# Keeping two split weight slots across the token groups of the mixer's output projection

A Trainium2 kernel in raw Bass, reviewed for correctness before it was run.

## The reference

~~~python
import jax, jax.numpy as jnp
from jax import lax
import numpy as np
D_MODEL = 1024
BATCH = 1
SEQ = 512
DEPTH = 2
GRID_W = 64
CTX_LEN = 256
D_MIX = D_MODEL
D_FOURIER = D_MIX // 2
FOURIER_GROUPS = 8
FOURIER_GW = D_FOURIER // FOURIER_GROUPS
D_MLSTM = D_MIX - D_FOURIER
MLSTM_HEADS = 4
MLSTM_HD = D_MLSTM // MLSTM_HEADS
N_GATE = 4 * MLSTM_HEADS
D_IN = D_FOURIER + 2 * D_MLSTM + N_GATE
CONV_K = 3
CHUNK = 128
D_FF = 2816
N_MOD = 9
FFN_RES = 0.5
EPS = 1e-6
kernel_name = "hybrid_fourier_mlstm_macaron_dit"
def rmsnorm(x, w):
    xf = x.astype(jnp.float32)
    y = xf * lax.rsqrt(jnp.mean(xf * xf, axis=-1, keepdims=True) + EPS)
    return (y * w.astype(jnp.float32)).astype(x.dtype)
def _mod(m, j):
    return m[..., 3 * j, :], m[..., 3 * j + 1, :], m[..., 3 * j + 2, :]
def _pre(x, nw, shift, scale):
    return rmsnorm(x, nw) * (1 + scale) + shift
def swiglu(h, w_in_ff, w_out_ff):
    gu = h @ w_in_ff
    g, u = gu[..., :D_FF], gu[..., D_FF:]
    return (jax.nn.silu(g) * u) @ w_out_ff
def _ffn_sublayer(x, mod, j, nw_pre, nw_post, w_in_ff, w_out_ff):
    shift, scale, gate = _mod(mod, j)
    y = swiglu(_pre(x, nw_pre, shift, scale), w_in_ff, w_out_ff)
    return x + FFN_RES * gate * rmsnorm(y, nw_post)
def fourier_mix(xf, w_fmix):
    b_, s_, _ = xf.shape
    xg = xf.astype(jnp.float32).reshape(b_, s_, FOURIER_GROUPS, FOURIER_GW)
    y = jnp.fft.fft2(xg, axes=(1, 3), norm="ortho").real.astype(xf.dtype)
    y = jnp.einsum("bsgc,gcd->bsgd", y, w_fmix)
    return y.reshape(b_, s_, D_FOURIER)
def grid_conv(x, w, b):
    b_, s_, c_ = x.shape
    rows = s_ // GRID_W
    img = x.reshape(b_, rows, GRID_W, c_)
    y = lax.conv_general_dilated(img, w[:, :, None, :].astype(x.dtype), (1, 1), "SAME",
                                 dimension_numbers=("NHWC", "HWIO", "NHWC"),
                                 feature_group_count=c_)
    return y.reshape(b_, s_, c_) + b
def seq_conv(x, w, b):
    c_ = x.shape[-1]
    y = lax.conv_general_dilated(x, w[:, None, :].astype(x.dtype), (1,), "SAME",
                                 dimension_numbers=("NWC", "WIO", "NWC"),
                                 feature_group_count=c_)
    return y + b
def _split_proj(u):
    xf = u[..., :D_FOURIER]
    xm = u[..., D_FOURIER:D_FOURIER + D_MLSTM]
    z = u[..., D_FOURIER + D_MLSTM:D_FOURIER + 2 * D_MLSTM]
    g = u[..., D_FOURIER + 2 * D_MLSTM:]
    return xf, xm, z, g
def _mlstm_inputs(xm, xconv, g, w_qkv, gate_b):
    b_, s_, _ = xm.shape
    heads = lambda t: t.reshape(b_, s_, MLSTM_HEADS, MLSTM_HD)
    q = jnp.einsum("bshd,hde->bhse", heads(xconv), w_qkv[0]).astype(jnp.float32)
    k = (jnp.einsum("bshd,hde->bhse", heads(xconv), w_qkv[1]) * MLSTM_HD ** -0.5).astype(jnp.float32)
    v = jnp.einsum("bshd,hde->bhse", heads(xm), w_qkv[2]).astype(jnp.float32)
    gp = g.astype(jnp.float32) + gate_b.reshape(-1).astype(jnp.float32)
    gp = jnp.transpose(gp.reshape(b_, s_, 4, MLSTM_HEADS), (2, 0, 3, 1))
    gates = (gp[0], jax.nn.log_sigmoid(gp[1]), gp[2], jax.nn.log_sigmoid(gp[3]))
    return q, k, v, gates
def _flip(t):
    return jnp.flip(t, axis=2)
def _chunk(t):
    return t.reshape(t.shape[:2] + (t.shape[2] // CHUNK, CHUNK) + t.shape[3:])
def mlstm_states(k, v, ig, lf, state0):
    kc, vc = _chunk(k), _chunk(v)
    igc, lfc = _chunk(ig), _chunk(lf)
    b = jnp.cumsum(lfc, axis=-1)
    b_tot = b[..., -1]
    a = b_tot[..., None] - b + igc
    m_loc = jnp.max(a, axis=-1)
    w = jnp.exp(a - m_loc[..., None])
    c_loc = jnp.einsum("bhcsd,bhcse->bhcde", vc * w[..., None], kc)
    n_loc = jnp.einsum("bhcs,bhcse->bhce", w, kc)
    def step(carry, xs):
        c_st, n_st, m_st = carry
        cl, nl, ml, bt = xs
        m_new = jnp.maximum(bt + m_st, ml)
        dec = jnp.exp(bt + m_st - m_new)
        inj = jnp.exp(ml - m_new)
        c_new = dec[..., None, None] * c_st + inj[..., None, None] * cl
        n_new = dec[..., None] * n_st + inj[..., None] * nl
        return (c_new, n_new, m_new), (c_st, n_st, m_st)
    xs = (jnp.moveaxis(c_loc, 2, 0), jnp.moveaxis(n_loc, 2, 0),
          jnp.moveaxis(m_loc, 2, 0), jnp.moveaxis(b_tot, 2, 0))
    final, prev = lax.scan(step, state0, xs)
    prev = tuple(jnp.moveaxis(t, 0, 2) for t in prev)
    return prev, final
def mlstm_outputs(q, k, v, ig, lf, prev):
    c_prev, n_prev, m_prev = prev
    qc, kc, vc = _chunk(q), _chunk(k), _chunk(v)
    igc, lfc = _chunk(ig), _chunk(lf)
    b = jnp.cumsum(lfc, axis=-1)
    log_inter = b + m_prev[..., None]
    log_intra = b[..., :, None] - b[..., None, :] + igc[..., None, :]
    scan_order = jnp.tril(jnp.ones((CHUNK, CHUNK), dtype=bool))
    log_intra = jnp.where(scan_order, log_intra, -jnp.inf)
    m_t = jnp.maximum(log_inter, jnp.max(log_intra, axis=-1))
    w_intra = jnp.exp(log_intra - m_t[..., None])
    w_inter = jnp.exp(log_inter - m_t)
    s = jnp.einsum("bhctd,bhcsd->bhcts", qc, kc) * w_intra
    num = (jnp.einsum("bhcts,bhcsd->bhctd", s, vc)
           + w_inter[..., None] * jnp.einsum("bhcde,bhcte->bhctd", c_prev, qc))
    den = jnp.sum(s, axis=-1) + w_inter * jnp.einsum("bhce,bhcte->bhct", n_prev, qc)
    h = num / jnp.maximum(jnp.abs(den), jnp.exp(-m_t))[..., None]
    return h.reshape(q.shape)
def _bidir_outputs(q, k, v, gates, prev_f, prev_b):
    i_f, f_f, i_b, f_b = gates
    h_f = mlstm_outputs(q, k, v, i_f, f_f, prev_f)
    h_b = mlstm_outputs(_flip(q), _flip(k), _flip(v), _flip(i_b), _flip(f_b), prev_b)
    return h_f + _flip(h_b)
def head_norm(h, w):
    mu = jnp.mean(h, axis=-1, keepdims=True)
    var = jnp.mean(jnp.square(h - mu), axis=-1, keepdims=True)
    hn = (h - mu) * lax.rsqrt(var + EPS)
    b_, _, s_, _ = h.shape
    hn = jnp.transpose(hn, (0, 2, 1, 3)).reshape(b_, s_, D_MLSTM)
    return hn * w.astype(jnp.float32)
def _combine(xf, h_sum, z, w_fmix, hn_w, w_out):
    yf = fourier_mix(xf, w_fmix)
    ym = head_norm(h_sum, hn_w).astype(z.dtype) * jax.nn.sigmoid(z)
    return jnp.concatenate([yf, ym], axis=-1) @ w_out
def setup_inputs(seed: int = 0) -> dict:
    key = jax.random.key(seed)
    ks = jax.random.split(key, 20)
    nrm = lambda k, shape, s: jax.random.normal(k, shape, jnp.float32) * s
    forget_bias = jnp.linspace(3.0, 6.0, MLSTM_HEADS, dtype=jnp.float32)
    gb = nrm(ks[14], (DEPTH, 4, MLSTM_HEADS), 0.1)
    gb = gb + jnp.stack([jnp.zeros_like(forget_bias), forget_bias,
                         jnp.zeros_like(forget_bias), forget_bias])[None]
    return {
        "x": nrm(ks[0], (BATCH, SEQ, D_MODEL), 1.0),
        "c": nrm(ks[1], (BATCH, D_MODEL), 1.0),
        "ctx": nrm(ks[2], (BATCH, CTX_LEN, D_MODEL), 1.0),
        "c_ctx": nrm(ks[3], (D_MODEL,), 1.0),
        "w_ada": nrm(ks[4], (DEPTH, D_MODEL, N_MOD * D_MODEL), 0.5 * D_MODEL ** -0.5),
        "b_ada": nrm(ks[5], (DEPTH, N_MOD * D_MODEL), 0.02),
        "norm_w": 1.0 + nrm(ks[6], (DEPTH, 6, D_MODEL), 0.05),
        "w_ff_in": nrm(ks[7], (DEPTH, 2, D_MODEL, 2 * D_FF), D_MODEL ** -0.5),
        "w_ff_out": nrm(ks[8], (DEPTH, 2, D_FF, D_MODEL), D_FF ** -0.5),
        "w_in": nrm(ks[9], (DEPTH, D_MODEL, D_IN), D_MODEL ** -0.5),
        "w_fmix": nrm(ks[10], (DEPTH, FOURIER_GROUPS, FOURIER_GW, FOURIER_GW), FOURIER_GW ** -0.5),
        "conv_w": nrm(ks[11], (DEPTH, CONV_K, CONV_K, D_MLSTM), (CONV_K * CONV_K) ** -0.5),
        "conv_b": nrm(ks[12], (DEPTH, D_MLSTM), 0.02),
        "w_qkv": nrm(ks[13], (DEPTH, 3, MLSTM_HEADS, MLSTM_HD, MLSTM_HD), MLSTM_HD ** -0.5),
        "gate_b": gb,
        "mlstm_norm_w": 1.0 + nrm(ks[15], (DEPTH, D_MLSTM), 0.05),
        "w_out": nrm(ks[16], (DEPTH, D_MIX, D_MODEL), D_MIX ** -0.5),
    }
def reference(x, c, ctx, c_ctx, w_ada, b_ada, norm_w, w_ff_in, w_ff_out, w_in, w_fmix,
              conv_w, conv_b, w_qkv, gate_b, mlstm_norm_w, w_out):
    b_ = x.shape[0]
    xl, xc = x, ctx
    zero = (jnp.zeros((b_, MLSTM_HEADS, MLSTM_HD, MLSTM_HD), jnp.float32),
            jnp.zeros((b_, MLSTM_HEADS, MLSTM_HD), jnp.float32),
            jnp.zeros((b_, MLSTM_HEADS), jnp.float32))
    for l in range(DEPTH):
        last = l == DEPTH - 1
        nw = norm_w[l]
        mod_l = (jax.nn.silu(c) @ w_ada[l] + b_ada[l]).reshape(b_, 1, N_MOD, D_MODEL)
        mod_c = (jax.nn.silu(c_ctx) @ w_ada[l] + b_ada[l]).reshape(N_MOD, D_MODEL)
        xl = _ffn_sublayer(xl, mod_l, 0, nw[0], nw[1], w_ff_in[l, 0], w_ff_out[l, 0])
        xc = _ffn_sublayer(xc, mod_c, 0, nw[0], nw[1], w_ff_in[l, 0], w_ff_out[l, 0])
        sh_l, sc_l, g_l = _mod(mod_l, 1)
        sh_c, sc_c, g_c = _mod(mod_c, 1)
        ul = _pre(xl, nw[2], sh_l, sc_l) @ w_in[l]
        uc = _pre(xc, nw[2], sh_c, sc_c) @ w_in[l]
        xf_l, xm_l, z_l, gp_l = _split_proj(ul)
        xf_c, xm_c, z_c, gp_c = _split_proj(uc)
        cv_l = jax.nn.silu(grid_conv(xm_l, conv_w[l], conv_b[l]))
        cv_c = jax.nn.silu(seq_conv(xm_c, conv_w[l, 1], conv_b[l]))
        q_l, k_l, v_l, gates_l = _mlstm_inputs(xm_l, cv_l, gp_l, w_qkv[l], gate_b[l])
        q_c, k_c, v_c, gates_c = _mlstm_inputs(xm_c, cv_c, gp_c, w_qkv[l], gate_b[l])
        prev_cf, st_f = mlstm_states(k_c, v_c, gates_c[0], gates_c[1], zero)
        prev_cb, st_b = mlstm_states(_flip(k_c), _flip(v_c), _flip(gates_c[2]),
                                     _flip(gates_c[3]), zero)
        prev_lf, _ = mlstm_states(k_l, v_l, gates_l[0], gates_l[1], st_f)
        prev_lb, _ = mlstm_states(_flip(k_l), _flip(v_l), _flip(gates_l[2]),
                                  _flip(gates_l[3]), st_b)
        h_l = _bidir_outputs(q_l, k_l, v_l, gates_l, prev_lf, prev_lb)
        y_l = _combine(xf_l, h_l, z_l, w_fmix[l], mlstm_norm_w[l], w_out[l])
        xl = xl + g_l * rmsnorm(y_l, nw[3])
        xl = _ffn_sublayer(xl, mod_l, 2, nw[4], nw[5], w_ff_in[l, 1], w_ff_out[l, 1])
        if not last:
            h_c = _bidir_outputs(q_c, k_c, v_c, gates_c, prev_cf, prev_cb)
            y_c = _combine(xf_c, h_c, z_c, w_fmix[l], mlstm_norm_w[l], w_out[l])
            xc = xc + g_c * rmsnorm(y_c, nw[3])
            xc = _ffn_sublayer(xc, mod_c, 2, nw[4], nw[5], w_ff_in[l, 1], w_ff_out[l, 1])
    return xl
_drawn_inputs = setup_inputs
def setup_inputs(seed=0):
    import zlib
    import numpy as np
    out = dict(_drawn_inputs(seed))
    spreads = {}
    factors = {'conv_b': 3.072, 'mlstm_norm_w': 4.469}
    for name, (base, spread) in spreads.items():
        noise = np.random.default_rng([zlib.crc32(name.encode()), seed]).standard_normal(out[name].shape)
        drawn = base * np.exp(spread * noise) if base else spread * noise
        out[name] = __import__('jax').numpy.asarray(drawn.astype(out[name].dtype))
    for name, factor in factors.items():
        out[name] = (out[name] * factor).astype(out[name].dtype)
    return out
~~~

## The kernel before

This version passed the check below.

Parts that the change does not touch are left out, as marked.

~~~python
from contextlib import ExitStack, contextmanager
import numpy as np
import concourse.bass as bass
from concourse import mybir
F32 = mybir.dt.float32
F32R = mybir.dt.float32r
BF16 = mybir.dt.bfloat16
ALU = mybir.AluOpType
ACT = mybir.ActivationFunctionType
AX_X = mybir.AxisListType.X
P = 128
D = 1024
KC = D // P
SEQ, CTX = 512, 256
TOK = SEQ + CTX
NT, NTL = TOK // P, SEQ // P
DEPTH = 2
D_FF = 2816
FC = D_FF // P
HEADS, HD = 4, 128
GW = 384
GT = GW // P
SLOT = 2048
HB = 512
EPS = 1e-6
NEG = -1e30
START = 1
HV = HD + 1
XN = 2 * KC * TOK
HG = FC * GW
A_H = XN
A_YS = A_H + 8 * GW
A_DUMMY = A_YS + 3 * D
A_XM = A_YS
A_QKVW = A_XM + HEADS * TOK
A_FW = A_QKVW + 12 * P
A_TRI = A_FW + 4 * P
A_DFTG = A_H + 2 * HG - 256
A_CONV = A_H + HG + 8 * GW
A_GATE = A_CONV + HEADS * TOK
A_DFT = 0
A_XAB = A_DFT + 4 * SEQ // 2 + 2 * CTX
A_HEAD = A_XAB + NT * P
HALVES = 9 * D // HB
UNITS_IN = {(0, 0): 4 * [2, 2, 2, 1] + [2, 2], (0, 2): 6 * [2, 1, 1], (1, 0): 4 * [2, 1] + 10 * [2]}
UNITS_OUT = {(0, 0): (range(10), (1, 3, 5, 7, 8, 9)), (0, 2): (range(10), (8, 9)), (1, 0): (range(10), (8, 9))}
LEAD = 4
ST = FC - LEAD
def plan():
# ... lines 50 to 53 left out
    for l in range(DEPTH):
        for j in range(3):
# ... lines 56 to 72 left out
            slot += s["in_slots"] + len(groups) * k_slots
            hj += 2 * len(groups) * k_slots
            y += sum(groups)
            done += sum(groups) - len(groups)
            xn += 0 if final else sum(groups)
            gate += 1
# ... lines 79 to 83 left out
    return subs
SUBS = plan()
class Count:
    def __init__(self, eng, sem):
        self.eng, self.sem, self.n, self.term = eng, sem, 0, 0
    def mark(self, ins):
        ins.then_inc(self.sem, 1)
        self.n += 1
    def wait(self):
        self.eng.wait_ge(self.sem, self.n + self.term)
    def link(self, ins):
        self.mark(ins)
        self.wait()
    def wait_back(self, back):
        self.eng.wait_ge(self.sem, self.n - back + self.term)
    @contextmanager
    def loop(self, trips, per):
        base = self.n
        with self.eng.Fori(0, trips) as i:
            self.term = i * per
            yield i
        assert self.n - base == per, (self.n - base, per)
        self.term = 0
        self.n = base + trips * per
def scan_k(d, t):
    return (t + 2) % NT if d == 0 else NT - 1 - t
def scan_t(d, k):
    return (k + 4) % NT if d == 0 else NT - 1 - k
def scan_col(d, k, h):
    return d * 32 + k * 4 + h
def tiles_of(sub):
    first = sub["groups"][0]
    return [list(range(first)), list(range(first, sum(sub["groups"])))]
def head_tiles(sub):
    n = sum(sub["groups"])
    return [list(range(min(GT, n))), list(range(GT, n))]
def streams(half):
    return 1 if half >= (DEPTH - 1) * HALVES + 10 else 2
def build(nc, x_in, w_ada0, w_ada_t, c_row_in, w_ff_in, w_ff_out, w_in, w_gates, w_out, w_qkv, cvec_in, gate_b_in,
          b_col_in, nw_col_in, nw_out_in, convw_in, convb_in, hn_w_in, fmix_in, dft_l_in, dft_c_in, dft_g_in, tri_in, x_out, gate_out_rows, nm_store, out):
    ctx = ExitStack()
    with ctx:
        def sb(name, shape, dt=F32):
            return ctx.enter_context(nc.sbuf_tensor(name, shape, dt))
        inner = ExitStack()
        t13 = inner.enter_context(nc.sbuf_tensor("t13", [P, 2, 2, KC // 2, GW], F32R))
        inner.close()
        x = sb("x", [P, NT, D])
        inner = ExitStack()
        xn_hi = inner.enter_context(nc.sbuf_tensor("xn_hi", [P, KC, TOK], F32R))
        xn_lo = inner.enter_context(nc.sbuf_tensor("xn_lo", [P, KC, TOK], F32R))
        inner.close()
        arena = sb("arena", [P, XN + 2 * HG])
        hj_all = sb("hj_all", [P, 2, 4, GW], F32R)
        hj_hi, hj_lo = ([hj_all[:, a, i, :] for i in range(4)] for a in range(2))
        raw = [sb(f"raw{i}", [P, SLOT]) for i in range(2)]
        inner = ExitStack()
        w_sum = inner.enter_context(nc.sbuf_tensor("w_sum", [P, 2, 2, SLOT], F32))
        inner.close()
        w_all = sb("w_all", [P, 2, 2, SLOT], F32R)
        w_hi, w_lo = ([w_all[:, i, a, :] for i in range(2)] for a in range(2))
        acc = sb("acc", [P, 2, HB])
        junk = sb("junk", [P, D], BF16)
# ... lines 147 to 164 left out
        ps = ctx.enter_context(nc.psum_tensor("ps", [P, 8, 512], F32))
# ... lines 166 to 169 left out
        dummy = at(A_DUMMY, D)
        def gate_weight(par):
            both = w_hi[par][:, 0:KC * 32].rearrange("p (k a j) -> p k a j", k=KC, a=2)
            return both[:, :, 0], both[:, :, 1], raw[par][:, 0:KC * 16].rearrange("p (k j) -> p k j", k=KC)
# ... lines 174 to 295 left out
        S = {}
# ... lines 297 to 307 left out
        ).split():
            S[name] = ctx.enter_context(nc.semaphore("s_" + name))
        S["ada_first"] = [ctx.enter_context(nc.semaphore(f"s_ada_first{i}")) for i in range(4)]
        S["ada0_raw"] = [ctx.enter_context(nc.semaphore(f"s_ada0_raw{i}")) for i in range(8)]
        N_SLOTS = SUBS[-1]["slot"] + SUBS[-1]["in_slots"] + SUBS[-1]["k_slots"]
# ... lines 313 to 366 left out
        def mixer_act(act, sub, split_w, first_out, late_split, load_constants, gate_store):
# ... lines 368 to 371 left out
            def evac(ch):
                n = n0 + ch // 2 + (1 if ch >= 4 else 0)
                act.wait_ge(S["w_used"], 2 * n + ch % 2 + 1 + START)
                if ch < 4:
                    ins = nc.scalar.activation(xmT[:, ch, GW:TOK], ps[:, ch, 0:GW], ACT.Copy)
# ... lines 377 to 381 left out
            def conv_silu(h):
                act.wait_ge(S["conv"], 4 * m + h + 1)
                nc.scalar.activation(convT[:, h, :], convT[:, h, :], ACT.Silu).then_inc(S["conv_silu"], 1)
            def split(s):
                split_w(n0 + s, (n0 + s) % 2, s == 2)
            def lead_out(ch, turned):
# ... lines 388 to 508 left out
        def mixer_dve(dve, own, sub, split_w, first_out, gate_cols):
# ... lines 510 to 514 left out
            v8 = lambda a: a.rearrange("p (d c) -> p d c", d=2)
            def split(s):
                split_w(n0 + s, (n0 + s) % 2, s == 2)
            def conv(h):
# ... lines 519 to 526 left out
                R, C = SEQ // 64, 64
# ... lines 528 to 536 left out
            def gates_copy():
                dve.wait_ge(S["w_used"], 2 * (n0 + 3) + START)
                nc.vector.tensor_tensor(g_fold[0:32], ident[0:32, 0:16], ident[0:32, 16:32], ALU.add)
                nc.vector.tensor_copy(acc[0:32, :, 0:GW], ps[0:32, 6:8, 0:GW]).then_inc(S["g_cp"], 1)
# ... lines 541 to 672 left out
            def mixed(h):
# ... lines 674 to 680 left out
                ins.then_inc(S["mix_done"], 1)
            dve.wait_ge(S["w_used"], 2 * (n0 + 7) + START)
            link(nc.vector.memset(vtok[:, :, HD:HV], 1.0))
            link(nc.vector.memset(cst[:, :, 0, :], 0.0))
# ... lines 685 to 713 left out
        def mixer_pe(pe, sub, turn_late, banks_free, gate_rows):
# ... lines 715 to 719 left out
            def chunk(ch, groups):
                n = n0 + ch // 2 + (1 if ch >= 4 else 0)
                pe.wait_ge(S["w_lo"], n + 1 + START)
                if ch >= 4:
                    pe.wait_ge(S["win_evac"], 12 * m + ch - 2)
# ... lines 725 to 752 left out
            n = n0 + 2
            pe.wait_ge(S["w_lo"], n + 1 + START)
            both = w_hi[n % 2][:, 0:KC * 32].rearrange("p (k j) -> p k j", k=KC)
            for k in range(KC):
# ... lines 757 to 895 left out
        def _(sp):
            loop = plain_loop(sp)
            def load(n, par, src, width=SLOT, split=None):
                if not isinstance(n, int) or n >= 2:
                    sp.wait_ge(S["w_lo"], n - 1 + START)
                dst = raw[par][:, 0:width] if split is None else raw[par][:].rearrange("p (c n) -> p c n", c=split)
                sp.dma_start(dst, src).then_inc(S[f"w_raw{par}"], 16)
            def unit(count, half, u):
                l, h = divmod(half, HALVES)
                sp.wait_ge(S["ada_used"], 2 * count + START)
                src = w_ada_t[l].rearrange("(h u) p k -> u p h k", u=4)[u, :, h, :]
                sp.dma_start(acc[:].rearrange("p a n -> p (a n)"), src).then_inc(S["ada_raw"], 16)
            def first_half(i):
                src = w_ada0.rearrange("(k p) n -> p k n", p=P)[:, :, i * HB:(i + 1) * HB]
                sp.dma_start(ada0(i), src).then_inc(S["ada_first"][i], 16)
            def last_columns():
                src = w_ada0.rearrange("(k p) n -> p k n", p=P)[:, :, 3 * HB + 2 * P:4 * HB]
                sp.dma_start(ada0_part(), src).then_inc(S["ada_first"][2], 16)
            def first_units(i, units):
                for u in units:
                    sp.dma_start(ada0_t(i)[:, u, :], w_ada_t[0, 4 * i + u]).then_inc(S["ada0_raw"][4 * (i - 2) + u], 16)
            def load_x(tiles, name):
                for t in tiles:
                    sp.dma_start(x[:, t, :], x_in[t]).then_inc(S[name], 16)
            def maxima_store(sub):
                m = sub["mix"]
                sp.wait_ge(S["g_rows"], m + 1)
                for d in range(2):
                    for t in range(NT):
                        p0 = d * 32 + 4 * scan_k(d, t)
                        sp.dma_start(nm_store[:, d, t, :], m_row[p0:p0 + 4]).then_inc(S["nm_st"], 16)
            def maxima_load(sub, h):
                k, n_out = 4 * sub["mix"] + h, sum(sub["groups"])
                if h == 0:
                    sp.wait_ge(S["nm_st"], 16 * 2 * NT * (sub["mix"] + 1))
                    sp.wait_ge(S["w_used"], 2 * (sub["slot"] + 7) + START)
                    sp.wait_ge(S["dft_in"], 32 * (sub["mix"] + 1))
                elif h > 1:
                    sp.wait_ge(S["io_mm"], 2 * (k - 1))
                sp.dma_start(wt(h)[:, :, 0:n_out, :], nm_store[h:h + 1, :, 0:n_out, :].to_broadcast([P, 2, n_out, P])).then_inc(S[f"nm_in{h % 2}"], 16)
            sp.dma_start(cvec[:], cvec_in).then_inc(S["c_in"], 16)
            first_half(0)
            for dst, src in ((b_col[:], b_col_in), (nw_col[:], nw_col_in)):
                sp.dma_start(dst, src).then_inc(S["early_consts"], 16)
            first_units(2, (0, 1))
            first_half(1)
# ... lines 942 to 945 left out
            last_columns()
            load(0, 0, w_ff_in[0, 0, 0])
            load_x(range(GT, NT), "x_late")
            load(1, 1, w_ff_in[0, 0, 1])
            for dst, src in ((nw_out[:], nw_out_in), (convw[:], convw_in), (convb[:], convb_in), (hn_w[:], hn_w_in), (gate_b[:], gate_b_in)):
                sp.dma_start(dst, src).then_inc(S["consts"], 16)
            for sub in SUBS:
                l, j, n0 = sub["l"], sub["j"], sub["slot"]
                par0 = n0 % 2
                if sub["kind"] == "ffn":
                    for k in range(LEAD):
                        if n0 + k > 1:
                            load(n0 + k, (par0 + k) % 2, w_ff_in[l, j // 2, k])
                    w = w_ff_out[l, j // 2].rearrange("(s c p) n -> s p c n", c=2, p=P)
                    ahead = range(LEAD, FC + LEAD)
                    load(n0 + LEAD, (par0 + LEAD) % 2, w_ff_in[l, j // 2, 0])
                    for k in ahead:
                        if k + 1 in ahead:
                            load(n0 + k + 1, (par0 + k + 1) % 2, w_ff_in[l, j // 2, k + 1 - LEAD])
                        if k == LEAD and sub["fast"] and sub["st"]:
                            sp.wait_ge(S["xs"], sub["xn"])
                            for t in range(NT):
                                sp.dma_start(x_out[t], x[:, t, :]).then_inc(S["xs_out"], 16)
                        if k == FC + LEAD - 1:
                            load(n0 + sub["in_slots"], (par0 + sub["in_slots"]) % 2, w[0], split=2)
                        if sub["fast"] and k >= 2 * LEAD:
                            for what in sub["units_in"][k - 2 * LEAD]:
                                unit(*what)
                else:
                    src = w_in[l].rearrange("(k p) n -> p k n", p=P)
                    for s in range(7):
                        if s == 2:
                            load(n0 + 2, par0, w_gates[l], KC * 16)
                        else:
                            c0 = (D // 2, 3 * D // 4, 0, 0, D // 4, D, 5 * D // 4)[s]
                            load(n0 + s, (par0 + s) % 2, src[:, :, c0:c0 + 256], split=KC)
                    w = w_out[l].rearrange("(s c p) n -> s p c n", c=2, p=P)
                for g in range(len(sub["groups"])):
                    pb = (n0 + sub["in_slots"] + g * sub["k_slots"]) % 2
                    held = None
                    for s, n, par, what, st in out_steps(sub, g, loop, 0):
                        if sub["kind"] == "mix" or g or not isinstance(s, int) or s:
                            load(n, (pb + par) % 2, w[s], split=2)
                        if sub["fast"] and g == 0 and isinstance(s, int) and s == 1:
                            sp.wait_ge(S["prod"], 6 * ST * (sub["st"] + 1) - 1)
                            if sub["st"]:
                                sp.wait_ge(S["xs_out"], 16 * NT * sub["st"])
                            for t in range(NT):
                                sp.dma_start(x[:, t, :], (x_out if sub["st"] else x_in)[t]).then_inc(S["x_back"], 16)
                        if sub["kind"] == "mix" and g == 0 and s == 1:
                            maxima_store(sub)
                            maxima_load(sub, 0)
                            maxima_load(sub, 1)
                        if sub["kind"] == "mix" and g == 0 and s == 2:
                            maxima_load(sub, 2)
                            maxima_load(sub, 3)
                        if held is not None:
                            unit(*held)
                        held = what
            for p_ in range(NTL):
                sp.wait_ge(S["x_new"], SUBS[-1]["y"] + p_ + 1)
                sp.dma_start(out[p_], x[:, p_, :]).then_inc(S["out_dma"], 16)
            sp.wait_ge(S["out_dma"], 16 * NTL)
        @block.gpsimd
        def _(pool):
            nc.gpsimd.memset(ones[:, 0:1], 1.0)
            nc.gpsimd.memset(eps, EPS)
            nc.gpsimd.memset(ident[:], 0.0).then_inc(S["pool_consts"], 1)
            pool.wait_ge(S["pool_consts"], 1)
            nc.gpsimd.affine_select(out=ident[:], in_=ident[:], compare_op=ALU.not_equal, fill=1.0, base=0,
                                    pattern=[[-1, P]], channel_multiplier=1).then_inc(S["pool_consts"], 1)
            steps = Count(pool, S["fold"])
            def fold(sub, h):
# ... lines 1019 to 1070 left out
            def rebuild(sub):
                pool.wait_ge(S["xn_done"], sub["xn"])
                for kh in range(2):
                    hi, lo = x_block(sub, kh, 0)
                    nc.gpsimd.tensor_tensor(t_raw(sub, kh), hi.bitcast(F32), lo.bitcast(F32), ALU.add).then_inc(S["t_x"], 1)
            def sums(sub, q, par, first=False, second=False):
                n, tq = q + (sub["slot"] + 2 * LEAD), q + ST * sub["st"]
                a11, a12, a21, a22 = (raw[par][:, i * HB:(i + 1) * HB] for i in range(4))
                s21 = s_sum(sub["slot"] % 2, first)
                pool.wait_ge(S[f"w_raw{par}"], n * 8 + (16 - 8 * par))
                if second:
                    pool.wait_ge(S["w_used"], 2 * (sub["slot"] + 2 * LEAD) + START)
                elif not first:
                    pool.wait_ge(S["q_lo"], tq * 3 - 1)
# ... lines 1085 to 1090 left out
            pool.wait_ge(S["mod_made"], 1)
            pool.wait_ge(S["w_hi"], 1)
            pool.wait_ge(S["w_lo"], START)
            nc.gpsimd.tensor_tensor(w_lo[0][:, 0:SLOT], raw[0][:], w_hi[0][:, 0:SLOT].bitcast(F32), ALU.subtract).then_inc(S["w_lo"], 1)
            pool.wait_ge(S["x_in"], 16 * GT)
            pool.wait_ge(S["x_late"], 16 * (NT - GT))
# ... lines 1097 to 1111 left out
        def _(act):
            loop = plain_loop(act)
            def split_w(n, par, narrow=False):
                if isinstance(n, int) and n >= N_SLOTS:
                    return
                act.wait_ge(S[f"w_raw{par}"], n * 8 + (16 - 8 * par))
                if not isinstance(n, int) or n >= 2:
                    act.wait_ge(S["w_used"], n * 2 - 2 + START)
                dst, src = gate_weight(par)[::2] if narrow else (w_hi[par], raw[par][:])
                nc.scalar.activation(dst, src, ACT.Copy).then_inc(S["w_hi"], 1)
            def hj(sub, g, c, hs, b):
                if g == 0:
                    if sub["kind"] == "ffn":
# ... lines 1125 to 1129 left out
                    else:
                        act.wait_ge(S["mix_done"], HEADS * sub["mix"] + c - HEADS + 1)
                act.wait_ge(S["w_used"], hs - 3 + START)
                w = sub["groups"][g] * P
                nc.scalar.activation(split_h(sub, b)[0][:, 0:w], hidden(sub, g, c), ACT.Copy).then_inc(S["hj_hi"], 1)
# ... lines 1135 to 1170 left out
            def square_y(sub, g, i):
# ... lines 1172 to 1174 left out
                else:
                    act.wait_ge(S["w_used"], 2 * n_end + START)
                mean_square(sub["y"] + g * sub["groups"][0] + i, i, psum_tile(i))
            def late_stat(prev, sub, i):
# ... lines 1179 to 1255 left out
            def gate_silu(sub, k, n, f, s, groups):
                act.wait_ge(S["w_used"], n * 2 + 2 + START)
                for part in in_parts(sub, groups):
                    b, col, _, wd = part
# ... lines 1260 to 1297 left out
            def pair_hi(sub, i, r, first=False):
                par0 = sub["slot"] % 2
                ins = nc.scalar.activation(pair_out(par0, i, 0), pair_raw(par0, i, raw[r], first), ACT.Copy)
                ins.then_inc(S["w_hi" if i == 3 else "q_hi"], 1)
            def copy_out(sub, i, bank_):
                nc.scalar.activation(fast_tmp(sub, i), ps[:, bank_, 0:sub["wide"]], ACT.Copy).then_inc(S["snap"], 1)
            def fast_in(sub):
                n0, st = sub["slot"], ST * sub["st"]
                par0, n1 = n0 % 2, n0 + 2 * LEAD
                for k, n, f, s in tail_steps(sub):
                    if k < 2 * LEAD - 1:
                        split_w(n + 1, (par0 + s + 1) % 2)
                    else:
                        act.wait_ge(S[f"w_raw{par0}"], n1 * 8 + (16 - 8 * par0))
                        act.wait_ge(S["w_used"], 2 * (n1 - 1) + START)
                        pair_hi(sub, 0, par0)
                        act.wait_ge(S["s_sum"], 2 * st + 1)
# ... lines 1315 to 1318 left out
                    if k == LEAD + 2:
# ... lines 1320 to 1322 left out
                        t_hi(sub, 3, 4)
                act.wait_ge(S["w_used"], 2 * n1 + START)
                act.wait_ge(S["s_sum"], 2 * st + 2)
                pair_hi(sub, 2, par0)
                pair_hi(sub, 3, par0)
                t_hi(sub, 4, 6)
                for q, s in fast_steps(sub, loop, 0):
# ... lines 1330 to 1335 left out
                    if not last:
                        act.wait_ge(S[f"w_raw{r}"], (n + 1) * 8 + (16 - 8 * r))
                        act.wait_ge(S["prod"], tq * 6 + 2)
                        pair_hi(sub, 0, r)
# ... lines 1340 to 1350 left out
                    nc.scalar.activation(fast_tmp(sub, 2 * s), fast_tmp(sub, 2 * s), ACT.Silu).then_inc(S["silu11"], 1)
                    act.wait_ge(S["prod"], tq * 6 + 6)
                    if not last:
                        act.wait_ge(S["s_sum"], tq * 2 + 4)
                        pair_hi(sub, 2, r)
                    else:
                        first_out(sub)
                    act.wait_ge(S["c12"], tq + 1)
                    nc.scalar.activation(fast_tmp(sub, 2 * s + 1), fast_tmp(sub, 2 * s + 1), ACT.Silu).then_inc(S["silu"], 1)
                    if not last:
                        act.wait_ge(S["w_used"], n * 2 + 2 + START)
                        pair_hi(sub, 3, r)
            prev = None
            for sub in SUBS:
                l, j, n0 = sub["l"], sub["j"], sub["slot"]
                par0 = n0 % 2
                if sub["kind"] == "ffn":
                    lead(prev, sub)
                    if sub["final"]:
                        gate_store(sub, 2)
                        act.wait_ge(S["gate_st"], 16 * (sub["gate"] + 1))
                    fast_in(sub)
                else:
                    to_mixer(prev, sub)
                    mixer_act(act, sub, split_w, first_out, lambda i: late_split(prev, sub, i), load_constants, gate_store)
                for g in range(len(sub["groups"])):
                    nb = n0 + sub["in_slots"] + g * sub["k_slots"]
                    pb = nb % 2
                    if g:
                        for c in range(2):
                            hj(sub, g, c, 2 * nb + c, 2 * pb + c)
                    if g == 1:
                        evacuate(sub, 0)
                        if sub["kind"] == "mix":
                            act.wait_ge(S["x_new"], sub["y"] + 1)
                            prenorm_stat(sub["xn"], 0, 0)
                    done = 0
                    for s, n, par, what, st in out_steps(sub, g, loop, 0):
                        more = not (isinstance(s, int) and (s == sub["k_slots"] - 1 or sub["kind"] == "mix" and g == 0 and s == 0))
                        ahead = (pb + par + 1) % 2
                        if sub["kind"] == "mix" and g and 0 < s < sub["groups"][0]:
                            prenorm_scale(sub["xn"] + s, s, s)
                        if more:
                            hj(sub, g, s * 2 + 2, n * 2 + 2, 2 * ahead)
                        if sub["kind"] == "ffn" or g or s:
                            split_w(n + 1, ahead)
                        if more:
                            hj(sub, g, s * 2 + 3, n * 2 + 3, 2 * ahead + 1)
                        if sub["kind"] == "mix" and g and s == 0:
                            prenorm_scale(sub["xn"], 0, 0)
                        if g == 0 and isinstance(s, int) and s < 2:
                            if s:
                                gate_load(sub)
                            elif sub["kind"] == "ffn" and not sub["final"]:
                                gate_store(sub, 6)
                        if st is not None:
                            stage(sub, 0, st)
                            done = st + 1
                if sub["final"]:
                    evacuate(sub, 0)
                for s in range(done, norm_stages(sub, 0)):
                    stage(sub, 0, s)
                if sub["final"]:
                    break
                prev = sub
        @block.vector
        def _(dve):
            own = Count(dve, S["dve"])
            dve.sem_inc(S["w_lo"], START)
            dve.sem_inc(S["ada_used"], START)
            def split_w(n, par, narrow=False):
                if isinstance(n, int) and n >= N_SLOTS:
                    return
                dve.wait_ge(S["w_hi"], n + 1)
                if not isinstance(n, int) or n >= 2:
                    dve.wait_ge(S["w_used"], n * 2 - 2 + START)
                hi, lo, src = gate_weight(par) if narrow else (w_hi[par], w_lo[par], raw[par][:])
                nc.vector.tensor_tensor(lo, src, hi.bitcast(F32), ALU.subtract).then_inc(S["w_lo"], 1)
            def hj(sub, g, c, q, hs, b):
                w = sub["groups"][g] * P
                hi, lo = split_h(sub, b)
                dve.wait_ge(S["hj_hi"], q + 1)
                dve.wait_ge(S["w_used"], hs - 3 + START)
                nc.vector.tensor_tensor(lo[:, 0:w], hidden(sub, g, c), hi[:, 0:w].bitcast(F32), ALU.subtract).then_inc(S["hj_lo"], 1)
            def unit(count, half, u):
# ... lines 1436 to 1439 left out
                for s in range(n_streams):
                    dve.wait_ge(S["ada_used"], count * 2 + (s + START))
                    ins = nc.vector.scalar_tensor_tensor(out=junk[:], in0=acc[:].rearrange("p a n -> p (a n)"), scalar=1.0,
                                                         in1=silu_row[:, s, :], op0=ALU.mult, op1=ALU.mult,
# ... lines 1444 to 1451 left out
            def finish_units(h, hl, units):
                dve.wait_ge(S["ada_used"], units * 2 + START)
                add_bias(h, hl, ada_col[:])
            def finish_col(h, hl, bank_):
# ... lines 1456 to 1585 left out
            prenorm_lo(2, 2, first_bank(2))
            dve.wait_ge(S["w_lo"], 1 + START)
            for t in range(GT, NT):
                prenorm_rs(t, t)
# ... lines 1590 to 1638 left out
            def pair_lo(sub, q, i, r, first=False):
                par0, tq = sub["slot"] % 2, q + ST * sub["st"]
                if i == 3:
                    dve.wait_ge(S["w_hi"], q + (sub["slot"] + 2 * LEAD + 1))
                else:
                    dve.wait_ge(S["q_hi"], tq * 3 + (i + 1))
                ins = nc.vector.tensor_tensor(pair_out(par0, i, 1), pair_raw(par0, i, raw[r], first),
                                              pair_out(par0, i, 0).bitcast(F32), ALU.subtract)
                ins.then_inc(S["w_lo" if i == 3 else "q_lo"], 1)
            def fast_in(sub):
                n0, st = sub["slot"], ST * sub["st"]
# ... lines 1650 to 1678 left out
                for q in range(ST):
# ... lines 1680 to 1706 left out
                    else:
                        first_out(sub)
                    if len(units) > 1:
                        unit(*units[1])
                    dve.wait_ge(S["silu11"], tq + 1)
                    dve.wait_ge(S["w_used"], n * 2 + 2 + START)
                    nc.vector.tensor_tensor(fast_out(sub, 0, f), g_h, ps[:, a, 0:w], ALU.mult)
                    dve.wait_ge(S["silu"], n - n0 + (sub["proj"] + 1))
                    dve.wait_ge(S["c22"], tq + 1)
                    nc.vector.tensor_tensor(fast_out(sub, 1, f), u_h, p5, ALU.mult).then_inc(S["h_done"], 1)
                    if not last:
                        pair_lo(sub, q + 1, 3, r)
            prev = None
            for sub in SUBS:
                l, j, n0 = sub["l"], sub["j"], sub["slot"]
                par0 = n0 % 2
                if sub["kind"] == "ffn":
                    lead(prev, sub)
                    if sub["final"]:
                        gate_cols(sub)
                    fast_in(sub)
                else:
                    to_mixer(prev, sub)
                    mixed = mixer_dve(dve, own, sub, split_w, first_out, gate_cols)
                if sub["next"]:
                    if sub["kind"] == "ffn":
                        gate_cols(sub)
                    make_mod(*sub["next"])
                for g in range(len(sub["groups"])):
                    nb = n0 + sub["in_slots"] + g * sub["k_slots"]
                    q0 = sub["hj"] + g * 2 * sub["k_slots"]
                    pb = nb % 2
                    if g:
                        for c in range(2):
                            hj(sub, g, c, q0 + c, 2 * nb + c, 2 * pb + c)
                    if g == 1:
                        evacuate(sub, 0)
                        if sub["kind"] == "mix":
                            prenorm_rs(sub["xn"], 0)
                    done = 0
                    for s, n, par, what, st in out_steps(sub, g, own.loop, 0):
                        more = not (isinstance(s, int) and (s == sub["k_slots"] - 1 or sub["kind"] == "mix" and g == 0 and s == 0))
                        ahead = (pb + par + 1) % 2
                        if more:
                            hj(sub, g, s * 2 + 2, s * 2 + (q0 + 2), n * 2 + 2, 2 * ahead)
                        if sub["kind"] == "ffn" or g or s:
                            split_w(n + 1, ahead)
                        if more:
                            hj(sub, g, s * 2 + 3, s * 2 + (q0 + 3), n * 2 + 3, 2 * ahead + 1)
                        if sub["kind"] == "mix" and g == 0 and s == 1:
                            mixed(HEADS - 1)
                        if what is not None:
                            unit(*what)
                        if st is not None:
                            stage(sub, 0, st)
                            done = st + 1
                if sub["final"]:
                    evacuate(sub, 0)
                for s in range(done, norm_stages(sub, 0)):
                    stage(sub, 0, s)
                if sub["final"]:
                    break
                prev = sub
        @block.tensor
        def _(pe):
            loop = plain_loop(pe)
            mm = nc.tensor.matmul
            pe.sem_inc(S["w_used"], START)
            def project_in(sub, n, par, b, groups=(0, 1)):
                pe.wait_ge(S["w_lo"], n + 1 + START)
                hi = w_hi[par][:].rearrange("p (c k n) -> p k c n", k=KC, c=2)
                lo = w_lo[par][:].rearrange("p (c k n) -> p k c n", k=KC, c=2)
                for c in range(2):
                    for k in range(KC):
                        for i, (w, xx) in enumerate(((hi, xn_hi), (hi, xn_lo), (lo, xn_hi))):
                            for part, col, t0, wd in in_parts(sub, groups):
                                ins = mm(ps[:, 4 * b + part + c, col:col + wd], w[:, k, c, :], xx[:, k, t0:t0 + wd],
                                         start=(k == 0 and i == 0), stop=(k == KC - 1 and i == 2))
                ins.then_inc(S["w_used"], 2)
# ... lines 1786 to 1794 left out
            def fast_slot(sub, q, s):
# ... lines 1796 to 1812 left out
                product(par0, 4, x_block(sub, 1, 1), b, False).then_inc(S["prod"], 1)
                pe.wait_ge(S["w_lo"], n + 1 + START)
                pe.wait_ge(S["t_lo"], 4 * sub["st"] + 4)
                pe.wait_ge(S["c22"], tq + 1)
                product(par0, 6, t_block(sub, 4), a, False).then_inc(S["w_used"], 2)
            def project_out(sub, g, s, n, par, q0, first, last):
                halves = [split_h(sub, 2 * par + c) for c in range(2)]
                hi = w_hi[par][:].rearrange("p (c n) -> p c n", c=2)
                lo = w_lo[par][:].rearrange("p (c n) -> p c n", c=2)
                pe.wait_ge(S["w_lo"], n + 1 + START)
                def part(i, c):
                    for a, (xx, w) in enumerate(((halves[c][0], hi), (halves[c][0], lo), (halves[c][1], hi))):
# ... lines 1825 to 1830 left out
                if last or (first and g == 1):
                    pe.wait_ge(S["hj_lo"], s * 2 + (q0 + 2))
                    for i in range(n_tiles):
                        if g == 1 and first:
# ... lines 1835 to 1842 left out
                for c in range(2):
                    pe.wait_ge(S["hj_lo"], s * 2 + (q0 + c + 1))
                    opening = sub["kind"] == "mix" and first and c == 0
                    for i in ((1, 2, 0) if n_tiles == 3 else (1, 0)) if opening else range(n_tiles):
# ... lines 1847 to 1966 left out
def kernel(x, c, ctx, c_ctx, w_ada, b_ada, norm_w, w_ff_in, w_ff_out, w_in, w_fmix, conv_w, conv_b, w_qkv, gate_b,
# ... lines 1968 to 2027 left out
    args = {k: nc.dram_tensor(k, a.shape, mybir.dt.from_np(a.dtype), kind="ExternalInput").ap() for k, a in arrays.items()}
    args["gate_out_rows"] = nc.dram_tensor("gate_out_rows", (2 * KC, P), F32, kind="Internal").ap()
    args["nm_store"] = nc.dram_tensor("nm_store", (HEADS, 2, NT, P), F32, kind="Internal").ap()
    args["x_out"] = nc.dram_tensor("x_out", (NT, P, D), F32, kind="Internal").ap()
    args["out"] = nc.dram_tensor("out", (NTL, P, D), F32, kind="ExternalOutput").ap()
# ... lines 2033 to 2036 left out
~~~

## The change

The mixer's output projection streams the four row slots of `w_out` once for each token group. After group 0 the last two slots still sit split in `w_hi` and `w_lo`, so group 1 starts with those rows and then loads rows 0 and 1. This saves two weight loads and two hi/lo splits per mixer. `out_row` and `out_chunk` permute weights and hidden chunks together, and plain semaphore increments replace the skipped loads and splits so that the global slot numbering stays unchanged.

~~~diff
--- before.py
+++ after.py
@@ -110,8 +110,24 @@
 def scan_t(d, k):
     return (k + 4) % NT if d == 0 else NT - 1 - k
 def scan_col(d, k, h):
     return d * 32 + k * 4 + h
+KEPT = 2
+KEEP = ('mix',)
+def kept(sub, g, s):
+    return g == 1 and sub["kind"] in KEEP and isinstance(s, int) and s < KEPT
+def kept_next(sub, g, s):
+    if isinstance(s, int) and s == sub["k_slots"] - 1:
+        return g + 1 < len(sub["groups"]) and kept(sub, g + 1, 0)
+    return isinstance(s, int) and kept(sub, g, s + 1)
+def out_row(sub, g, s):
+    if g == 0 or sub["kind"] not in KEEP:
+        return s
+    return s + (sub["k_slots"] - KEPT) if kept(sub, g, s) else s - KEPT
+def out_chunk(sub, g, s, u):
+    if kept(sub, g, s) or isinstance(s, int):
+        return 2 * out_row(sub, g, s) + u
+    return s * 2 + (u - 2 * KEPT * (g == 1 and sub["kind"] in KEEP))
 def tiles_of(sub):
     first = sub["groups"][0]
     return [list(range(first)), list(range(first, sum(sub["groups"])))]
 def head_tiles(sub):
@@ -983,10 +999,13 @@
                 for g in range(len(sub["groups"])):
                     pb = (n0 + sub["in_slots"] + g * sub["k_slots"]) % 2
                     held = None
                     for s, n, par, what, st in out_steps(sub, g, loop, 0):
-                        if sub["kind"] == "mix" or g or not isinstance(s, int) or s:
-                            load(n, (pb + par) % 2, w[s], split=2)
+                        if kept(sub, g, s):
+                            sp.wait_ge(S["w_lo"], n - 1 + START)
+                            sp.sem_inc(S[f"w_raw{(pb + par) % 2}"], 16)
+                        elif sub["kind"] == "mix" or g or not isinstance(s, int) or s:
+                            load(n, (pb + par) % 2, w[out_row(sub, g, s)], split=2)
                         if sub["fast"] and g == 0 and isinstance(s, int) and s == 1:
                             sp.wait_ge(S["prod"], 6 * ST * (sub["st"] + 1) - 1)
                             if sub["st"]:
                                 sp.wait_ge(S["xs_out"], 16 * NT * sub["st"])
@@ -1377,9 +1396,9 @@
                     nb = n0 + sub["in_slots"] + g * sub["k_slots"]
                     pb = nb % 2
                     if g:
                         for c in range(2):
-                            hj(sub, g, c, 2 * nb + c, 2 * pb + c)
+                            hj(sub, g, out_chunk(sub, g, 0, c), 2 * nb + c, 2 * pb + c)
                     if g == 1:
                         evacuate(sub, 0)
                         if sub["kind"] == "mix":
                             act.wait_ge(S["x_new"], sub["y"] + 1)
@@ -1390,13 +1409,15 @@
                         ahead = (pb + par + 1) % 2
                         if sub["kind"] == "mix" and g and 0 < s < sub["groups"][0]:
                             prenorm_scale(sub["xn"] + s, s, s)
                         if more:
-                            hj(sub, g, s * 2 + 2, n * 2 + 2, 2 * ahead)
-                        if sub["kind"] == "ffn" or g or s:
+                            hj(sub, g, out_chunk(sub, g, s + 1, 0), n * 2 + 2, 2 * ahead)
+                        if kept_next(sub, g, s):
+                            act.sem_inc(S["w_hi"], 1)
+                        elif sub["kind"] == "ffn" or g or s:
                             split_w(n + 1, ahead)
                         if more:
-                            hj(sub, g, s * 2 + 3, n * 2 + 3, 2 * ahead + 1)
+                            hj(sub, g, out_chunk(sub, g, s + 1, 1), n * 2 + 3, 2 * ahead + 1)
                         if sub["kind"] == "mix" and g and s == 0:
                             prenorm_scale(sub["xn"], 0, 0)
                         if g == 0 and isinstance(s, int) and s < 2:
                             if s:
@@ -1737,9 +1758,9 @@
                     q0 = sub["hj"] + g * 2 * sub["k_slots"]
                     pb = nb % 2
                     if g:
                         for c in range(2):
-                            hj(sub, g, c, q0 + c, 2 * nb + c, 2 * pb + c)
+                            hj(sub, g, out_chunk(sub, g, 0, c), q0 + c, 2 * nb + c, 2 * pb + c)
                     if g == 1:
                         evacuate(sub, 0)
                         if sub["kind"] == "mix":
                             prenorm_rs(sub["xn"], 0)
@@ -1747,13 +1768,15 @@
                     for s, n, par, what, st in out_steps(sub, g, own.loop, 0):
                         more = not (isinstance(s, int) and (s == sub["k_slots"] - 1 or sub["kind"] == "mix" and g == 0 and s == 0))
                         ahead = (pb + par + 1) % 2
                         if more:
-                            hj(sub, g, s * 2 + 2, s * 2 + (q0 + 2), n * 2 + 2, 2 * ahead)
-                        if sub["kind"] == "ffn" or g or s:
+                            hj(sub, g, out_chunk(sub, g, s + 1, 0), s * 2 + (q0 + 2), n * 2 + 2, 2 * ahead)
+                        if kept_next(sub, g, s):
+                            dve.sem_inc(S["w_lo"], 1)
+                        elif sub["kind"] == "ffn" or g or s:
                             split_w(n + 1, ahead)
                         if more:
-                            hj(sub, g, s * 2 + 3, s * 2 + (q0 + 3), n * 2 + 3, 2 * ahead + 1)
+                            hj(sub, g, out_chunk(sub, g, s + 1, 1), s * 2 + (q0 + 3), n * 2 + 3, 2 * ahead + 1)
                         if sub["kind"] == "mix" and g == 0 and s == 1:
                             mixed(HEADS - 1)
                         if what is not None:
                             unit(*what)
~~~

## The check

The check is the build for the chip, then a run in the instruction-level simulator with its race detector on. The run must end, and the outputs must be finite and agree with the reference within bounds. The ways it can end:

A. it passes
B. a data race: two accesses to the same memory (SBUF, PSUM or DRAM) that nothing orders, a PSUM bank conflict among them
C. a semaphore race: a wait that different increments can meet, or an increment or clear that is not ordered with a wait and can change what the wait sees
D. deadlock or hang: instructions wait on each other for ever, whether the build finds the cycle, the simulator stops, or the run times out
E. NaN or inf turns up in an output or on the way
F. wrong values: finite, but they differ from the reference by more than the check allows
G. a read of memory that was never written or still holds another tile's data, or an access out of bounds
H. the build refuses the kernel: no space, an operand or instruction that the hardware rules do not allow, or a check of the builder such as low-precision accumulation
I. the chip stops the program with an error

## The review, before the run

Let b be the first output slot of a mixer, with `START = 1`. Group 0 uses b..b+3 and group 1 uses b+4..b+7. The kept slots are b+4 and b+5.

**Index mapping.** With `k_slots = 4`, group 1 visits rows 2, 3, 0, 1 and chunks 4,5, 6,7, 0,1, 2,3. Slot b+4 has the parity of b+2 (row 2), and b+5 has the parity of b+3 (row 3). Weights and hidden chunks match, so only the summation order changes. Safe.

**FFN paths.** `KEEP` holds only `'mix'`. For a loop variable, `out_chunk(sub, g, s + 1, u)` gives `(s+1)*2+u`, the old value. Safe.

**Hidden data.** ACT waits for the fourth `mix_done` at group 0 chunk 7, before any group 1 chunk. Group 1's hidden block appears to start at `A_H + HG`. The A_YS/A_DUMMY area ends at `A_H + 7168`, below `HG = 8448`, so reading chunks 0..3 later should meet no overwrite.

**Reuse of `w_hi`/`w_lo`.** The next real split is b+6. It waits for `w_used` at `2(b+6)-2+START`, so PE has finished b+4. Slot b+7 likewise waits for b+5. Safe.

**`w_raw`.** SP waits for `w_lo >= n-1+START` before `sp.sem_inc(..., 16)`. The earlier DMA on that parity is then complete and its wait has passed. The next `split_w` needs the plain 16 and the new DMA's 16 together, so totals agree. The author ordered this increment explicitly.

**Counts.** Each kept slot adds one to `w_hi`, one to `w_lo` and 16 to `w_raw`. No total is short, so no deadlock shows.

**`w_hi`, order of increments.** In group 0 at s=2, ACT issues `split_w(n + 1, ahead)` for b+3, an activation with `.then_inc(S["w_hi"], 1)`. Then comes `hj` for chunk 7. At s=3 `more` is false, so the next relevant operation is `act.sem_inc(S["w_hi"], 1)`.

The waits in between are on `mix_done` and `w_used`. Neither implies that the b+3 activation has completed. The Trainium skill's PSUM page says a sequencer-only increment follows dispatch of earlier engine work, not its completion.

After b+2, `w_hi` is b+3. DVE's split of b+3 waits for `n + 1` = b+4. Either the activation or the plain increment can supply that step. If the plain one comes first, DVE subtracts a `w_hi[par]` that ACT is still writing. The 2048-column activation takes about 1.9 µs by the ScalarE page's figures, so the window is real unless `mix_done` happens to delay chunk 7.

**`w_lo`, same shape.** DVE issues the b+3 subtract with `.then_inc(S["w_lo"], 1)`, then `hj` for chunk 7, then `dve.sem_inc(S["w_lo"], 1)`. The waits in between are on `hj_hi` and `w_used`, and neither covers the subtract.

After b+2, `w_lo` is b+4. PE's wait for b+3 is `n + 1 + START` = b+5. Again two increments can meet it. PE may be busy with b+2 long enough to hide this in time, but that is timing and not an order.

The second plain increments, at group 1 s=0, come after `evacuate`. That should depend on PE finishing group 0, so they look harmless. The older `sem_inc` calls on `w_lo`, `ada_used` and `w_used` run at engine start, ahead of any engine work on the same semaphore. They do not establish that this order is safe.

**PSUM, shapes, dtypes.** Banks, start/stop flags, widths and `hj` buffer rotation are unchanged. No new uninitialised read appears.

**Least trust.** The first `act.sem_inc(S["w_hi"], 1)` at the group boundary, and its `dve.sem_inc(S["w_lo"], 1)` twin. Each needs a same-engine wait for the b+3 split. The main doubt is whether the simulator retires `sem_inc` in order behind engine instructions. If it does, the version passes. If it sees only the memory overlap, the report would be a data race.

Chances: A 36%, B 12%, C 44%, D 2%, E 1%, F 2%, G 1%, H 2%, I 0%.

Forecast: C

## The result

The version failed with a semaphore race.

~~~text
SemaphoreRace: DVE (I-5775) waits for semaphore $114 s_w_hi >= 59, which can be met by Activation (I-2336) (incremented it to 59) and also by Activation (I-2340) (incremented it to 60): on hardware the wait may pass after either.
~~~

## The repair

A later version passed the same check. Against the failing version:

~~~diff
--- before.py
+++ after.py
@@ -1406,19 +1406,21 @@
                     done = 0
                     for s, n, par, what, st in out_steps(sub, g, loop, 0):
                         more = not (isinstance(s, int) and (s == sub["k_slots"] - 1 or sub["kind"] == "mix" and g == 0 and s == 0))
                         ahead = (pb + par + 1) % 2
                         if sub["kind"] == "mix" and g and 0 < s < sub["groups"][0]:
                             prenorm_scale(sub["xn"] + s, s, s)
                         if more:
                             hj(sub, g, out_chunk(sub, g, s + 1, 0), n * 2 + 2, 2 * ahead)
                         if kept_next(sub, g, s):
-                            act.sem_inc(S["w_hi"], 1)
+                            if g == 0:
+                                act.wait_ge(S["w_hi"], n + 1)
+                                act.sem_inc(S["w_hi"], KEPT)
                         elif sub["kind"] == "ffn" or g or s:
                             split_w(n + 1, ahead)
                         if more:
                             hj(sub, g, out_chunk(sub, g, s + 1, 1), n * 2 + 3, 2 * ahead + 1)
                         if sub["kind"] == "mix" and g and s == 0:
                             prenorm_scale(sub["xn"], 0, 0)
                         if g == 0 and isinstance(s, int) and s < 2:
                             if s:
                                 gate_load(sub)
@@ -1765,19 +1767,21 @@
                         if sub["kind"] == "mix":
                             prenorm_rs(sub["xn"], 0)
                     done = 0
                     for s, n, par, what, st in out_steps(sub, g, own.loop, 0):
                         more = not (isinstance(s, int) and (s == sub["k_slots"] - 1 or sub["kind"] == "mix" and g == 0 and s == 0))
                         ahead = (pb + par + 1) % 2
                         if more:
                             hj(sub, g, out_chunk(sub, g, s + 1, 0), s * 2 + (q0 + 2), n * 2 + 2, 2 * ahead)
                         if kept_next(sub, g, s):
-                            dve.sem_inc(S["w_lo"], 1)
+                            if g == 0:
+                                dve.wait_ge(S["w_lo"], n + 1 + START)
+                                dve.sem_inc(S["w_lo"], KEPT)
                         elif sub["kind"] == "ffn" or g or s:
                             split_w(n + 1, ahead)
                         if more:
                             hj(sub, g, out_chunk(sub, g, s + 1, 1), s * 2 + (q0 + 3), n * 2 + 3, 2 * ahead + 1)
                         if sub["kind"] == "mix" and g == 0 and s == 1:
                             mixed(HEADS - 1)
                         if what is not None:
                             unit(*what)
                         if st is not None:
~~~

## Which parts matter

Each of these was run through the same check:

- only the part of the repair at lines 1415 to 1415 (from `act.sem_inc(S["w_hi"], 1)`) of the failing version: failed with a semaphore race ("SemaphoreRace: SP (I-319) waits for semaphore $115 s_w_lo >= 60, which can be met by DVE (I-5776) (incremented it to 60) and also by DVE (I-5780) (incremented it to 61): on hardware the wait may pass after either.")
- only the part of the repair at lines 1774 to 1774 (from `dve.sem_inc(S["w_lo"], 1)`) of the failing version: failed with a semaphore race, as before

## Why

**Slot numbers.** Four readings of the printed code place the fault:
- An FFN's first output slot is loaded right after 26 input slots, since `k` ends at `FC + LEAD - 1` = 25.
- `w_ff_out` gives 2816/256 = 11 row slots per group.
- The first FFN appears to have two groups (`TOK` = 768, `GW` = 384), so the mixer starts at slot 26 + 22 = 48.
- The mixer loads seven input slots, so its group 0 output uses slots 55 to 58, and group 1 uses 59 to 62 with 59 and 60 kept.

`plan()` is partly left out, but the tool's numbers fit this count.

**First message.** DVE splits slot 58 after `dve.wait_ge(S["w_hi"], n + 1)`, which waits for 59. On ACT, in group 0, the order is:
1. At s = 2, `split_w(n + 1, ahead)` issues the activation for slot 58, whose completion increments `w_hi`.
2. `hj` for chunk 7 follows.
3. At s = 3, `kept_next` is true, so `act.sem_inc(S["w_hi"], 1)` runs.

In program order the activation makes 59 (I-2336) and the plain increment makes 60 (I-2340). Nothing between them waits for the activation. The `w_used` wait in `hj`, `hs - 3 + START` = 2·57 + 1, has the same value as the one in `split_w`. The `mix_done` wait concerns other work. With `w_hi` at 58, either increment can bring 59, so DVE's wait does not prove that `w_hi[par]` is written.

**Second message.** `w_lo` starts at `START` = 1, so the subtract for slot 58 makes 60. `dve.sem_inc(S["w_lo"], 1)` makes 61, again with only `hj`'s waits between. SP's wait for kept slot 60, `sp.wait_ge(S["w_lo"], n - 1 + START)`, needs 60 and can be met by either. PE's wait for slot 58, `n + 1 + START`, has the same value, although the message names SP.

**Repair.** At group 0, s = 3, n is 58. `act.wait_ge(S["w_hi"], n + 1)` waits for 59 and `dve.wait_ge(S["w_lo"], n + 1 + START)` waits for 60. Each engine thus waits for its own split to complete before it adds anything, so only the split can supply that step. This is a real ordering and not a silenced check.

`sem_inc(..., KEPT)` adds both kept counts there, and `if g == 0` drops the second increment that stood at group 1, s = 0. Totals stay the same: `w_hi` goes 59 to 61 and `w_lo` goes 60 to 62. PE's waits of 61 and 62 for the kept slots are met by that one step.

**Parts.** Both hunks are needed. With only the ACT hunk the report moves to `w_lo`. With only the DVE hunk the check fails with a semaphore race as before. The row and chunk permutation and SP's `w_raw` increment are unchanged by the repair and are not the cause, though the `w_lo` wait in front of that increment is the one in the second message.

**Not settled.** Within a hunk, the wait and the merge into one `KEPT` step were never separated. Adding only the two waits and keeping the two single increments is not run. By the code the waits remove the reported ambiguity, but whether the checker would object to the increment at group 1, s = 0 is unknown.

## On a chip

It can do harm: the Trainium skill's PSUM page says a sequencer-only increment follows the dispatch of earlier engine work, not its completion. DVE could then subtract a half-written `w_hi` from `raw`, giving wrong values without an error. Whether the timing would line up, with `mix_done` or a busy PE in the way, and how large the error would be, no run shows.

## The review in hindsight

The forecast was right, and the tool's first message is the case the review worked out: "Either the activation or the plain increment can supply that step." What decided it was listing the waits between the slot b+3 activation and `act.sem_inc`, and seeing that "Neither implies that the b+3 activation has completed." It also named the `w_lo` twin, which the ACT-only run confirmed, and the remedy: a same-engine wait for the b+3 split.

There is one gap. The `w_raw` paragraph closed SP's path with "The author ordered this increment explicitly." What it says of the earlier DMA holds, since ACT passes its `w_raw` wait before either increment, but it did not ask which increments can meet the `w_lo` wait there. For kept slot b+5 that wait is `n - 1 + START` = b+5, the very value that the review later found two increments can meet for PE. The tool named SP's wait, which the review did not list among the affected ones. Putting b+5 into SP's line would have shown it.

The remark that the second increments at group 1 "look harmless" stays untested, because the repair merged them away.

## What to carry to other kernels

When skipped work is replaced by a plain `sem_inc` on a semaphore that engine instructions also increment on completion, first wait on that same engine for the last completion increment. Program order is not enough: the skill page says sequencer increments follow dispatch only. Then put numbers into every wait on that semaphore, on every engine, and ask which increments can supply the last step. Fix each such semaphore, because each message printed here names one race, and the `w_lo` race showed only after the `w_hi` one was mended.
